# A change to a kernel

A Trainium2 kernel in raw Bass. Each change is traced through the code before it is run; then its result is given, and at the end why.

## The inputs

From the reference program:

~~~python
D_MODEL = 2048
BATCH = 1
SEQ = 256
DEPTH = 2
MIX_WIDTH = D_MODEL
N_MIXERS = 4
GROUP_WIDTH = MIX_WIDTH // N_MIXERS
FN_HEADS = 4
FN_HEAD_DIM = GROUP_WIDTH // FN_HEADS
S5_GROUP_CH = 16
S5_GROUPS = GROUP_WIDTH // S5_GROUP_CH
S5_STATE = 64
HEAD_DIM = 128
ATT_HEADS = GROUP_WIDTH // HEAD_DIM
KV_HEADS = ATT_HEADS // 2
Q_BLOCK = 128
GRID_W = 64
ROPE_THETA = 10000.0
AXIS_ROT_DIM = HEAD_DIM // 2
RW_HEAD_DIM = 64
RW_HEADS = GROUP_WIDTH // RW_HEAD_DIM
RW_DECAY_LORA = 32
RW_AICL_LORA = 32
RW_GATE_LORA = 96
RW_GN_EPS = 64e-5
PEER_HEADS = 8
PEER_KEY_DIM = 128
PEER_HALF = PEER_KEY_DIM // 2
PEER_N_KEYS = 128
PEER_EXPERTS = PEER_N_KEYS * PEER_N_KEYS
PEER_TOPK = 16
PEER_CHUNK = 128
NORM_EPS = 1e-6
COL_SIZES = (GROUP_WIDTH, GROUP_WIDTH, ATT_HEADS * HEAD_DIM, KV_HEADS * HEAD_DIM,
             KV_HEADS * HEAD_DIM, GROUP_WIDTH, GROUP_WIDTH, GROUP_WIDTH, GROUP_WIDTH)
PROJ_WIDTH = sum(COL_SIZES)
kernel_name = 'hymba_style_hybrid_encoder_peer'
~~~

The reference program's inputs, by name, type and shape:

~~~text
x: float32 [1, 256, 2048]
norm_mix: float32 [2, 2048]
w_in: float32 [2, 2048, 4096]
fourier_w: float32 [2, 512, 512]
s5_lam_re: float32 [2, 2, 32, 64]
s5_lam_im: float32 [2, 2, 32, 64]
s5_log_step: float32 [2, 2, 32]
s5_b_re: float32 [2, 2, 32, 64, 16]
s5_b_im: float32 [2, 2, 32, 64, 16]
s5_c_re: float32 [2, 2, 32, 16, 64]
s5_c_im: float32 [2, 2, 32, 16, 64]
s5_d: float32 [2, 32, 16]
s5_w_glu: float32 [2, 512, 512]
attn_q_norm: float32 [2, 128]
attn_k_norm: float32 [2, 128]
rwkv_mu: float32 [2, 4, 2, 512]
rwkv_w0: float32 [2, 2, 512]
rwkv_w1: float32 [2, 2, 512, 32]
rwkv_w2: float32 [2, 2, 32, 512]
rwkv_a0: float32 [2, 2, 512]
rwkv_a1: float32 [2, 2, 512, 32]
rwkv_a2: float32 [2, 2, 32, 512]
rwkv_g1: float32 [2, 512, 96]
rwkv_g2: float32 [2, 96, 512]
rwkv_k_k: float32 [2, 512]
rwkv_k_a: float32 [2, 512]
rwkv_r_k: float32 [2, 8, 64]
rwkv_ln_w: float32 [2, 512]
rwkv_ln_b: float32 [2, 512]
branch_norm: float32 [2, 2048]
w_out: float32 [2, 2048, 2048]
norm_ffn: float32 [2, 2048]
peer_w_query: float32 [2, 2048, 1024]
peer_sub_keys: float32 [2, 8, 2, 128, 64]
peer_u: float32 [2, 16384, 2048]
peer_v: float32 [2, 16384, 2048]
~~~

## The kernel

This version passes the check below. Parts that the changes do not touch are left out, as marked.

~~~python
import math
from contextlib import ExitStack
import numpy as np
import concourse.bass as bass
from concourse import mybir
P = 128
F32 = mybir.dt.float32
U32 = mybir.dt.uint32
ALU = mybir.AluOpType
ACT = mybir.ActivationFunctionType
AX = mybir.AxisListType
DEPTH, SEQ, D = 2, 256, 2048
TB = SEQ // P
KT = D // P
GW = 512
GT = GW // P
# ... lines 17 to 19 left out
HEAD = 128
SCALE = HEAD ** -0.5
S5P, S5C, S5G = 64, 16, 32
CH = 32
NCH = SEQ // CH
# ... lines 25 to 40 stand in the diff
                  ("r_k", 4), ("ln_w", 4), ("ln_b", 4), ("branch", 16), ("s5_d", 4), ("q_norm", 1), ("k_norm", 1)):
    ROWS[_name] = (sum(n for _, n in ROWS.values()), _n)
NROWS = sum(n for _, n in ROWS.values())
assert NROWS <= P
MIX_TABLES = ("rot", "cos", "sin", "dft_ch", "dft_seq")
def constants(mixing):
    p = np.arange(P)[:, None]
    q = np.arange(P)[None, :]
    parts = {"ident": p == q, "ones": np.ones((P, P)), "heads": p // RH == q // RH}
# ... lines 50 to 54 left out
    parts["cos"] = np.tile(np.cos(ang).T, (2, 1))
    parts["sin"] = np.tile(np.sin(ang).T, (2, 1))
# ... lines 57 to 60 left out
    parts["dft_seq"] = np.concatenate([np.cos(sq), -np.sin(sq)], 2).reshape(P, TB * 2 * SEQ)
    s16, s32 = p // 16 == q // 16, p // CH == q // CH
    parts["m16U"], parts["m16L"] = s16 & (q > p), s16 & (q < p)
    parts["mXU"], parts["mXL"] = s32 & ~s16 & (q > p), s32 & ~s16 & (q < p)
    parts["m32U"], parts["m32L"] = s32 & (q > p), s32 & (q < p)
# ... lines 66 to 71 stand in the diff
    parts["eps_kk"] = np.full((P, 1), 1e-12)
    parts["eps_gn"] = np.full((P, 1), 64e-5)
    parts = {k: v for k, v in parts.items() if (k in MIX_TABLES) == mixing}
    where, at = {}, 0
    for k, v in parts.items():
        where[k] = (at, at + v.shape[1])
        at += v.shape[1]
    return np.concatenate([np.asarray(v, np.float64) for v in parts.values()], 1).astype(np.float32), where
class Steps:
    def __init__(self, engine, own):
        self.engine, self.own, self.count = engine, own, {}
    def __call__(self, instruction, sem=None, wait=True):
        sem = self.own if sem is None else sem
        instruction.then_inc(sem, 1)
        self.count[sem.name] = self.count.get(sem.name, 0) + 1
        if wait:
            self.engine.wait_ge(sem, self.count[sem.name])
def build(nc, t, out):
    _, where = constants(False)
    whole = ExitStack()
    with whole:
        first_sem = []
        def sem(name):
            s = whole.enter_context(nc.semaphore(name))
            first_sem.append(s)
            return s
        def sb(stack, name, shape, dt=F32):
            return stack.enter_context(nc.sbuf_tensor(name, shape, dt))
        def ps(stack, name, shape, dt=F32):
            return stack.enter_context(nc.psum_tensor(name, shape, dt))
        x = sb(whole, "x", [P, TB, D])
# ... lines 103 to 121 stand in the diff
            ycT = sb(rw, "ycT", [P, 16, SEQ])
            low = nc.sbuf_base
            rwT = sb(rw, "rwT", [P, 16, SEQ])
            mix = ExitStack()
            mixT = sb(mix, "mixT", [P, 16, SEQ])
            mixers(nc, t, layer, sem, sb, ps, c, col, x, pcol, mus, mixT, rwT, ycT)
            mix.close()
            arena = sb(rw, "arena", [P, 9 * 1024])
            bank = ps(rw, "bank", [P, 8, 512])
            out_w = {"place": arena[:, 0:8192].rearrange("p (i k n) -> p i k n", i=2, k=HALF_K),
# ... lines 132 to 147 stand in the diff
                def _(sp):
                    for s in first_sem[kept:]:
                        sp.sem_clear(s)
        with nc.Block() as block:
            @block.sync
            def _(sp):
                sp.dma_start(out[0].rearrange("(b p) d -> p b d", p=P), x[:]).then_inc(stored, 16)
                sp.wait_ge(stored, 16)
# ... lines 156 to 161 left out
EL = 16
def mixers(nc, t, layer, sem, sb, ps, c, col, x, pcol, mus, mixT, rwT, ycT):
# ... lines 164 to 168 left out
    dve_own, act_own = sem("pj_dve"), sem("pj_act")
    raw_in, wglu_in, exp_ready, turn_mm, turn_out = [sem("s5_" + n) for n in ("raw_in", "wglu_in", "exp", "turn_mm",
                                                                             "turn_out")]
    table_ready, bu_mm, bu_used, x_ready, y_mm = [sem("s5_" + n) for n in ("table", "bu_mm", "bu_used", "x", "y_mm")]
    c_ready, pre_ready, gelu_ready, glu_mm, glu_out = [sem("s5_" + n) for n in ("c", "pre", "gelu", "glu_mm", "glu_out")]
    w_four_in, unit_mm, unit_out, sq_ready = sem("at_w_in"), sem("at_mm"), sem("at_out"), sem("at_sq")
    qn_ready, rope_ready, max_ready, exps_ready, prob_ready = [sem("at_" + n) for n in ("qn", "rope", "max", "exp", "prob")]
    with ExitStack() as st:
        _, table_at = constants(True)
        tables = sb(st, "mix_tables", [P, table_at["dft_seq"][1]])
        def mt(name, a=None, b=None):
            lo, hi = table_at[name]
            return tables[:, lo if a is None else lo + a:hi if b is None else lo + b]
        rows = sb(st, "pj_rows", [P, P])
# ... lines 183 to 186 left out
        hT = sb(st, "pj_hT", [P, KT, SEQ])
# ... lines 188 to 193 left out
        table = sb(st, "s5_table", [P, 2, 2, 1024])
# ... lines 195 to 198 left out
        bank = ps(st, "pj_bank", [P, 8, 512])
# ... lines 200 to 204 left out
        left = pieces_at(8)
        assert PARTS * left == PARTS_BEFORE + PARTS_BATCH * 8 and left == len(PIECES) - 3
        flat = lambda a: a.rearrange("p h n -> p (h n)")
# ... lines 208 to 223 left out
        with nc.Block() as block:
            def rows_load(engine, which):
                for name, src in which:
# ... lines 227 to 230 left out
                    engine.dma_start(rows[a:a + n, :], r.rearrange("(n p) -> n p", p=P)).then_inc(rows_in, 16)
            @block.sync
            def _(sp):
                rows_load(sp, ROW_SRC)
                for i, name in enumerate(("s5_lam_re", "s5_lam_im")):
                    sp.dma_start(srow[32 * i:32 * i + 32, :],
                                 t[name][layer].rearrange("d (g e) p -> (d g) (e p)", e=2)).then_inc(rows_in, 16)
                sp.dma_start(ls2[64:96, :], t["s5_log_step"][layer].rearrange("d (g e) -> (d g) e", e=2))\
                    .then_inc(rows_in, 16)
                for n, u in enumerate(PIECES):
                    if n == 2:
                        for i, name in enumerate(("s5_b_re", "s5_b_im")):
                            sp.dma_start(raw[:, i].rearrange("p (q h) -> p q h", q=32),
                                         t[name][layer].rearrange("d (g e) p h -> (e p) (d g) h", e=2)).then_inc(raw_in, 16)
                        for i, name in enumerate(("s5_c_re", "s5_c_im")):
                            sp.dma_start(raw[:, 2 + i].rearrange("p (q n) -> p q n", q=8),
                                         t[name][layer].rearrange("d (q g) h p -> (g h) (d q) p", q=GT)).then_inc(raw_in, 16)
# ... lines 248 to 259 left out
            def _(pe):
                mmul, tr = nc.tensor.matmul, nc.tensor.transpose
# ... lines 262 to 275 left out
                def parts(first, count):
# ... lines 277 to 291 left out
                for u in range(8):
# ... lines 293 to 295 left out
                    for q in range(4):
                        j = d * 4 + q
                        src = bexp[part][:, 4 * j:4 * j + 4, :].rearrange("p a b -> p (a b)") if which == 0 \
# ... lines 299 to 669 left out
    V, src = nc.vector, rwT[:, 4 * kind + i, :]
# ... lines 671 to 687 left out
        mm = nc.tensor.matmul(bank[:, out_bank(n) + b, :], ycT[:, kh * HALF_K + k, b * P:b * P + P], out_w["place"][:, i % 2, k, :],
                              start=(kh == 0 and k == 0), stop=(kh == 1 and k == HALF_K - 1), skip_group_check=True)
    if last == TB * HALF_K:
        mm.then_inc(out_w["used"], 1)
def rwkv(nc, t, layer, sem, sb, bank, c, col, mus, rwT, ycT, arena, out_w):
# ... lines 693 to 697 left out
    def at(events, i, name):
        return i * len(events) + events.index(name) + 1
# ... lines 700 to 703 left out
    state_mm, out_mm, state_ready, y_ready = sem("rw_state_mm"), sem("rw_out_mm"), sem("rw_state"), sem("rw_y_ready")
    norm_sq, norm_mm, norm_root = sem("rw_norm_sq"), sem("rw_norm_mm"), sem("rw_norm_root")
    stat_mm, root_ready, sqd_ready = sem("rw_stat_mm"), sem("rw_root"), sem("rw_sqd")
    dve_own, act_own, sq_d_ready = sem("rw_dve_own"), sem("rw_act_own"), sem("rw_sq_d")
    Q = 2 * GT
    with ExitStack() as st:
# ... lines 710 to 713 left out
        low = sb(st, "rw_low", [P, SEQ])
# ... lines 715 to 723 left out
        sr, sk, sv, kk = [sb(st, f"rw_{n}", [P, SEQ]) for n in ("sr", "sk", "sv", "kkn")]
        kq = sb(st, "rw_kq", [P, SEQ])
        kd, kb, Pc, IP, Pe, D1, BH, KH, wend, BTc = [sb(st, f"rw_{n}", [P, 2, SEQ]) for n in
                                                     ("kd", "kb", "pc", "ip", "pe", "d1", "bh", "kh", "wend", "btc")]
# ... lines 728 to 745 left out
        flat = lambda a: a.rearrange("p a s -> p (a s)")
# ... lines 747 to 750 left out
        with nc.Block() as block:
            @block.sync
            def _(sp):
                for d in range(2):
                    sp.dma_start(w1[:, :, 32 * d:32 * d + 32], t["rwkv_w1"][layer, d].rearrange("(k p) n -> p k n", p=P))\
                        .then_inc(w_in, 16)
                    sp.dma_start(w1[:, :, 64 + 32 * d:96 + 32 * d],
                                 t["rwkv_a1"][layer, d].rearrange("(k p) n -> p k n", p=P)).then_inc(w_in, 16)
                sp.dma_start(g1[:], t["rwkv_g1"][layer].rearrange("(k p) n -> p k n", p=P)).then_inc(w_in, 16)
                for d in range(2):
                    sp.dma_start(w2[32 * d:32 * d + 32, :], t["rwkv_w2"][layer, d]).then_inc(up_in, 16)
                    sp.dma_start(w2[64 + 32 * d:96 + 32 * d, :], t["rwkv_a2"][layer, d]).then_inc(up_in, 16)
                sp.dma_start(g2[:], t["rwkv_g2"][layer]).then_inc(up_in, 16)
                sp.wait_ge(pe_ev, at(PE_EV, GT - 1, "gh1"))
                for i in range(EARLY + 2):
                    if i >= 2:
                        sp.wait_ge(out_w["used"], i - 1)
                    out_piece(nc, t, layer, out_w, sp, i)
# ... lines 769 to 1035 left out
            def _(dve):
# ... lines 1037 to 1108 left out
                for i in range(GT):
# ... lines 1110 to 1124 left out
                            do(V.tensor_tensor(mats["W"][:, d], mats["NT"][:, d],
                                               c("ident").unsqueeze(1).to_broadcast([P, 4, P]), ALU.add), wait=False)
# ... lines 1127 to 1139 left out
                            do(V.tensor_tensor(jk(mats["W"], d), bank[:, (0 if name == "w4" else 4) + d, :],
                                               jk(mats["W"], d), ALU.add), dve_ev, wait=False)
# ... lines 1142 to 1165 left out
                    for d in range(2):
                        pe(f"gh{d}")
                        dst = G[:, ::-1, 2 * i + d, :] if d else G[:, :, 2 * i + d, :]
                        src = bank[:, 2:6, 0:256].rearrange("p q (b n) -> p b q n", b=TB)[:, :, :, 0:RH]
# ... lines 1170 to 1198 left out
                for k in range(12, KT):
                    do(V.scalar_tensor_tensor(ycT[:, k, :], ycT[:, k, :], col("branch", k), rstd_d[:], ALU.mult, ALU.mult),
                       wait=(k == KT - 1))
def query_piece(nc, t, layer, query, engine, h):
    engine.dma_start(query["w"][:, h % WRING], t["peer_w_query"][layer][:, h * P:(h + 1) * P]
                     .rearrange("(k p) n -> p k n", p=P)).then_inc(query["w_in"][h % WRING], 16)
def query_products(nc, query, bank, hT, h, first, last):
    for k in range(first, last):
        mm = nc.tensor.matmul(bank[:, h % 2, 0:SEQ], query["w"][:, h % WRING, k, :], hT[k // 4][:, k % 4, :], start=(k == 0),
                              stop=(k == KT - 1), skip_group_check=True)
    return mm
def route(nc, t, layer, sem, sb, bank, c, col, x, ycT, hT, query, out_w):
    small_in, x_added, turn_mm = sem("rt_small_in"), sem("rt_x"), sem("rt_turn_mm")
    sums_ready, sum_ready, rms_ready = sem("rt_sums"), sem("rt_sum"), sem("rt_rms")
    hT_ready, sk_mm, sk_out = sem("rt_hT"), sem("rt_sk_mm"), sem("rt_sk_out")
    dve_own, act_own = sem("rt_dve"), sem("rt_act")
    with ExitStack() as st:
        sk, skT, rms, squares = query["sk"], query["skT"], query["rms"], query["squares"]
        ssq = sb(st, "rt_ssq", [P, 2, 4])
        with nc.Block() as block:
            @block.sync
            def _(sp):
                sp.dma_start(sk[:], t["peer_sub_keys"][layer].rearrange("h e k d -> k h e d")).then_inc(small_in, 16)
                for i in range(EARLY + 2, len(OUT_PIECES)):
                    sp.wait_ge(out_w["used"], i - 1)
                    out_piece(nc, t, layer, out_w, sp, i)
                for h in range(WRING):
                    query_piece(nc, t, layer, query, sp, h)
            @block.tensor
            def _(pe):
                tr = nc.tensor.transpose
                def turn(g):
                    pe.wait_ge(x_added, 2 * g + 2)
# ... lines 1232 to 1236 left out
                for i in range(EARLY, len(OUT_PIECES)):
                    if i == len(OUT_PIECES) - 2:
                        pe.wait_ge(small_in, 16)
                        pe.wait_ge(x_added, 2)
# ... lines 1241 to 1250 left out
                pe.wait_ge(query["w_in"][0], 16)
# ... lines 1252 to 1257 left out
            def _(act):
                do = Steps(act, act_own)
                A = nc.scalar
                for g in range(4):
                    if g == 2:
                        act.wait_ge(sk_mm, 1)
                        for i in range(2):
                            do(A.copy(skT[:, 4 * i:4 * i + 4].rearrange("p h k -> p (h k)"), bank[:, 6 + i, :]), sk_out)
                    for b in range(TB):
                        act.wait_ge(x_added, 2 * g + b + 1)
                        do(A.activation(squares[:], x[:, b, g * GW:(g + 1) * GW], ACT.Square,
                                        accum_out=ssq[:, b, g:g + 1]), sums_ready)
                act.wait_ge(sum_ready, 1)
                do(A.activation(rms[:, 1], rms[:, 0], ACT.Sqrt, scale=1.0 / D, bias=c("eps")), rms_ready)
            @block.vector
            def _(dve):
                do = Steps(dve, dve_own)
                V = nc.vector
                def turned(g):
                    dve.wait_ge(turn_mm, g + 1)
                    a = 6 if g == 3 else out_bank(g)
                    do(V.tensor_tensor(hT[g].rearrange("p k (b s) -> p b k s", b=TB),
                                       bank[:, a:a + 2, :].rearrange("p b (k s) -> p b k s", k=4),
                                       col("norm_ffn", 4 * g, 4).unsqueeze(1).unsqueeze(3).to_broadcast([P, TB, 4, P]),
                                       ALU.mult), hT_ready)
                for g in range(4):
                    if g == 3:
                        turned(0)
                        turned(1)
                    dve.wait_ge(out_w["used"], 5 + g)
                    for b in range(TB):
                        xs = x[:, b, g * GW:(g + 1) * GW]
                        do(V.tensor_tensor(xs, bank[:, out_bank(g) + b, :], xs, ALU.add), x_added)
                turned(2)
                turned(3)
                dve.wait_ge(sums_ready, 8)
# ... lines 1294 to 1300 stand in the diff
    best_ready, exp_ready, picks_ready, picks_mm, picks_out = [sem("ex_" + n) for n in ("best", "exp", "picks", "picks_mm",
# ... lines 1302 to 1329 stand in the diff
                def u_tile(i, slot, free):
                    if free is not None:
                        sp.wait_ge(tile_mm, free)
                    sp.dma_start(ring[:, slot, :], t["peer_uT"][layer, i].rearrange("p k e -> p (k e)"))\
                        .then_inc(tile_in[slot], 16)
# ... lines 1335 to 1338 left out
                for h in range(WRING, PEER_H):
                    sp.wait_ge(q_mm, h - WRING + 1)
# ... lines 1341 to 1350 left out
                for i in range(ahead):
                    v_tile(i, (TILES + i) % SLOTS, TILES + i + 1 - SLOTS)
                with sp.Fori(0, (TILES - ahead) // SLOTS) as lap:
                    for e in range(SLOTS):
# ... lines 1355 to 1360 stand in the diff
                def scores(h):
                    pe.wait_ge(q_out, h + 1)
                    if h:
                        pe.wait_ge(score_out, 2 * h)
# ... lines 1365 to 1370 left out
                for h in range(PEER_H):
                    pe.wait_ge(query["w_in"][h % WRING], 16 * (h // WRING + 1))
                    query_products(nc, query, bank, hT, h, 0 if h else 12, KT).then_inc(q_mm, 1)
                    if h == 4:
# ... lines 1375 to 1377 left out
                        mm.then_inc(rms_mm, 1)
                    if h != 1:
                        scores(max(h - 1, 0))
                scores(PEER_H - 1)
                def tile(j):
# ... lines 1383 to 1434 stand in the diff
                def scores_out(h):
                    act.wait_ge(score_mm, h + 1)
                    for b in range(TB):
                        A.activation(score[:, b * PEER_H + h], bank[:, 2:4, b * P:b * P + P], ACT.Copy,
                                     scale=query["rms"][:, 2, b:b + 1]).then_inc(score_out, 1)
                for h in range(PEER_H):
                    act.wait_ge(q_mm, h + 1)
                    A.copy(qT[:, h % 2, :], bank[:, h % 2, 0:SEQ]).then_inc(q_out, 1)
                    if h != 1:
                        scores_out(max(h - 1, 0))
# ... lines 1445 to 1479 stand in the diff
                V = nc.vector
                def top16(values, out_v, out_i):
                    rest = left[:, 0:values.shape[-1]]
                    do(V.max(out_v[:, 0:8], values))
# ... lines 1484 to 1487 left out
                def find(b, h):
                    dve.wait_ge(score_out, 2 * h + 2)
                    for i in range(2):
                        top16(score[:, b * PEER_H + h, i, :], top_v[:, i, :], top_i[:, i, :])
                    do(V.tensor_copy(top_f[:], top_i[:]), wait=False)
                    two = [P, TOPK, TOPK]
                    do(V.tensor_tensor(cand[:], top_v[:, 0].unsqueeze(2).to_broadcast(two),
                                       top_v[:, 1].unsqueeze(1).to_broadcast(two), ALU.add))
                    raw = picks[:, b, 2, h, :]
                    top16(cand[:].rearrange("p i j -> p (i j)"), raw, pos[:])
                    do(V.tensor_scalar(half_u[:, 0], pos[:], 4, None, ALU.logical_shift_right), wait=False)
                    do(V.tensor_scalar(half_u[:, 1], pos[:], 15, None, ALU.bitwise_and))
                    do(V.tensor_copy(half_f[:], half_u[:]))
                    three = [P, 2, TOPK, TOPK]
                    do(V.tensor_tensor(hot[:], half_f[:].unsqueeze(3).to_broadcast(three),
                                       c("iota", 0, TOPK).unsqueeze(1).unsqueeze(1).to_broadcast(three), ALU.is_equal))
                    do(V.tensor_tensor(hot[:], hot[:], top_f[:].unsqueeze(2).to_broadcast(three), ALU.mult))
                    do(V.tensor_reduce(picks[:, b, 0:2, h, :], hot[:], AX.X, ALU.add))
                def over_best(b):
                    g = picks[:, b, 2]
                    do(V.tensor_tensor(best[:, b], g, g[:, :, 0:1].to_broadcast([P, PEER_H, TOPK]), ALU.subtract), best_ready,
# ... lines 1509 to 1519 stand in the diff
                        V.tensor_scalar(hot2[:, g % 2, i, :], c("iota"), picksT[:, 1, n:n + 1], None, ALU.is_equal)
# ... lines 1521 to 1569 stand in the diff
        "branch_norm", "w_out", "norm_ffn", "peer_w_query", "peer_sub_keys", "peer_u", "peer_v"]
def kernel(**inputs):
# ... lines 1572 to 1578 stand in the diff
    t = {n[3:]: nc.dram_tensor(n, a.shape, mybir.dt.from_np(a.dtype), kind="ExternalInput").ap() for n, a in arrays.items()}
    out = nc.dram_tensor("out_x", (1, SEQ, D), F32, kind="ExternalOutput").ap()
    build(nc, t, out)
    r = run_bass_kernel_spmd(nc, [arrays], core_ids=[0])
    return r.results[0]["out_x"]
~~~

## The check

Each version is built for the chip and then run in the instruction-level simulator with its race detector on. The run must end, and the outputs must be finite and agree with the reference within bounds. A version can fail by a data race, a semaphore race, a deadlock, NaN or inf, wrong values, a read of memory that it has not written, or a refusal by the build. The simulator fills memory that was never written with NaN and refuses most reads of bytes that still belong to an earlier tile.

## Change 1, to the kernel above

~~~diff
--- before.py
+++ after.py
@@ -25,16 +25,24 @@
 CPB = P // CH
 RH = 64
 PEER_H, KEYS, TOPK = 8, 128, 16
+EXPERTS = KEYS * KEYS
 HALF_K = 8
 WRING = 3
 TILES = KEYS
 SLOTS = 3
+RING = 4
+SET, SETS, STEPS = 32, 3, 32
+DENSE = SEQ - SET * SETS
+ROWS_IN = SETS * 2 * STEPS
 GROUP = 4
-GROUPS = SEQ // GROUP
-FIRST = 60
-A_BANKS = (4, 5, 6)
-G_BANKS = (7, 0, 1)
-OUT_BANKS = (0, 1, 2, 3, 7, 6, 4, 5)
+GROUPS = DENSE // GROUP
+FIRST = 64
+BEFORE = 30
+WIDEN_0, EXPS_1, WIDEN_1, FOLD_0 = 2, 16, 90, 114
+WIDEN_2, FOLD_1, FOLD_1_AT = 36, 80, 152
+A_BANKS = (4, 5, 3)
+G_BANKS = (0, 1, 2)
+OUT_BANKS = (0, 1, 2, 3, 4, 5)
 T_A, T_B, T_Q, T_K, T_V, T_R, T_RK, T_RV, T_RZ = 0, 4, 8, 12, 14, 16, 20, 24, 28
 ROWS = {}
 for _name, _n in (("norm_mix", 16), ("norm_ffn", 16), ("mu", 32), ("w0", 8), ("a0", 8), ("k_k", 4), ("k_a", 4),
@@ -66,6 +74,7 @@
     parts["m32Ui"], parts["m32Li"] = s32 & (q >= p), s32 & (q <= p)
     parts["ident64"] = (p % RH) == np.arange(RH)[None, :]
     parts["iota"] = np.tile(np.arange(KEYS)[None, :], (P, 1))
+    parts["fold"] = (p % SET) == np.arange(SET)[None, :]
     parts["even"] = (p // S5C) % 2 == 0
     parts["odd"] = (p // S5C) % 2 == 1
     parts["eps"] = np.full((P, 1), NORM_EPS)
@@ -103,19 +112,24 @@
         consts = sb(whole, "consts", [P, where["eps_gn"][1]])
         pcol = sb(whole, "pcol", [P, NROWS])
         mus = sb(whole, "mus", [P, 16])
+        layer_base = sb(whole, "layer_base", [P, 1])
         def c(name, a=None, b=None):
             lo, hi = where[name]
             return consts[:, lo if a is None else lo + a:hi if b is None else lo + b]
         def col(name, i=0, n=1):
             at = ROWS[name][0] + i
             return pcol[:, at:at + n]
-        loaded, stored = sem("loaded"), sem("stored")
+        loaded, base_set, stored = sem("loaded"), sem("base_set"), sem("stored")
         with nc.Block() as block:
             @block.sync
             def _(sp):
                 sp.dma_start(consts[:], t["consts"]).then_inc(loaded, 16)
                 sp.dma_start(x[:], t["x"][0].rearrange("(b p) d -> p b d", p=P)).then_inc(loaded, 16)
                 sp.wait_ge(loaded, 32)
+            @block.vector
+            def _(dve):
+                dve.memset(layer_base[:], 0.0).then_inc(base_set, 1)
+                dve.wait_ge(base_set, 1)
         kept = len(first_sem)
         with nc.Fori(0, DEPTH) as layer:
             rw = ExitStack()
@@ -132,16 +146,15 @@
                      "in": [sem(f"out_w_in{i}") for i in range(2)], "used": sem("out_w_used")}
             rwkv(nc, t, layer, sem, sb, bank, c, col, mus, rwT, ycT, arena, out_w)
             KB = 1024
-            W = nc.alloc_sbuf_tensor_at("ex_W", [P, TILES, SEQ], F32, offset=low)
-            under = sb(rw, "under_W", [P, (low + 128 * KB - nc.sbuf_base) // 4])
-            at = lambda name, shape, kb, dt=F32: nc.alloc_sbuf_tensor_at(name, shape, dt, offset=int(low + kb * KB))
-            query = {"w": at("query_w", [P, WRING, KT, P], 52), "skT": at("skT", [P, PEER_H, KEYS], 76),
-                     "sk": at("rt_sk", [P, PEER_H, 2, KEYS // 2], 80), "squares": at("rt_squares", [P, GW], 84),
+            W = nc.alloc_sbuf_tensor_at("ex_W", [P, TILES, DENSE], F32, offset=low)
+            sb(rw, "under_W", [P, (low + 80 * KB - nc.sbuf_base) // 4])
+            at = lambda name, shape, kb: nc.alloc_sbuf_tensor_at(name, shape, F32, offset=low + kb * KB)
+            query = {"w": at("query_w", [P, WRING, KT, P], 56), "skT": at("skT", [P, PEER_H, KEYS], 4),
+                     "sk": at("rt_sk", [P, PEER_H, 2, KEYS // 2], 0), "squares": at("rt_squares", [P, GW], 8),
                      "rms": sb(rw, "rms", [P, 3, TB]), "w_in": [sem(f"query_in{i}") for i in range(WRING)]}
-            score = at("score", [P, TB * PEER_H, 2, KEYS], 112)
             hT = [ycT[:, 4 * g:4 * g + 4] for g in range(4)]
             route(nc, t, layer, sem, sb, bank, c, col, x, ycT, hT, query, out_w)
-            experts(nc, t, layer, sem, sb, at, bank, c, x, hT, score, query, W)
+            experts(nc, t, layer, sem, sb, bank, c, x, hT, query, W, low, layer_base)
             rw.close()
             with nc.Block() as block:
                 @block.sync
@@ -1294,7 +1307,9 @@
                 do(V.tensor_reduce(rms[:, 0], ssq[:], AX.X, ALU.add), sum_ready)
                 dve.wait_ge(rms_ready, 1)
                 do(V.reciprocal(rms[:, 2], rms[:, 1]))
-def experts(nc, t, layer, sem, sb, at, bank, c, x, hT, score, query, W):
+def served(j):
+    return BEFORE + max(j - FIRST + 1, 0) * 9 // 10
+def experts(nc, t, layer, sem, sb, bank, c, x, hT, query, W, low, layer_base):
     q_mm, q_out, score_mm, score_out = [sem("ex_" + n) for n in ("q_mm", "q_out", "score_mm", "score_out")]
     rms_wide, rms_mm, h_scaled = sem("ex_rms_wide"), sem("ex_rms_mm"), sem("ex_h_scaled")
     tile_in, tile_mm, tile_out = [sem(f"ex_tile_in{i}") for i in range(SLOTS)], sem("ex_tile_mm"), sem("ex_tile_out")
@@ -1302,28 +1317,45 @@
                                                                                      "picks_out")]
     hot_ready, gates_mm, gates_put, gates_times, tile_times = [sem("ex_" + n) for n in ("hot", "gates_mm", "gates_put",
                                                                                       "gates_times", "tile_times")]
-    out_mm, x_added, dve_own = sem("ex_out_mm"), sem("ex_x_added"), sem("ex_dve")
+    four_ready, rows_ready, place_free, dots_ready, gelu_ready, sums_ready = [sem("ex_" + n) for n in ("four", "rows", "place_free", "dots",
+                                                                                          "gelu", "sums")]
+    row_in = [sem(f"ex_row_in{i}") for i in range(RING)]
+    wide_mm, wide_out, fold_mm, fold_added = [sem("ex_" + n) for n in ("wide_mm", "wide_out", "fold_mm", "fold_added")]
+    out_mm, out_out, back_mm, x_added, dve_own = [sem("ex_" + n) for n in ("out_mm", "out_out", "back_mm", "x_added", "dve")]
     with ExitStack() as st:
+        at = lambda name, shape, kb, dt=F32: nc.alloc_sbuf_tensor_at(name, shape, dt, offset=int(low + kb * 1024))
+        qT, wide = at("ex_qT", [P, 2, SEQ], 10), at("ex_rms_w", [P, TB, P], 12)
+        score = at("score", [P, TB * PEER_H, 2, KEYS], 40)
         ring = sb(st, "ex_tile", [P, SLOTS, KT * P])
-        picksT = sb(st, "ex_picksT", [P, 3, SEQ])
+        place = sb(st, "ex_row", [P, RING, D])
+        h_wide = sb(st, "ex_h_wide", [P, D])
+        four = sb(st, "ex_four", [P, 4, P])
+        scratch = nc.sbuf_base
+        sums = sb(st, "ex_sums", [P, D])
         hot1 = sb(st, "ex_hot1", [P, 2, GROUP, KEYS])
+        before_hot = nc.sbuf_base
         hot2 = sb(st, "ex_hot2", [P, 2, GROUP, KEYS])
-        act_w = sb(st, "ex_gelu", [P, 2, SEQ])
-        qT = at("ex_qT", [P, 2, SEQ], 86)
-        wide = at("ex_rms_w", [P, TB, P], 88)
-        left = at("ex_left", [P, 256], 90)
-        cand = at("ex_cand", [P, TOPK, TOPK], 91)
-        hot = at("ex_match", [P, 2, TOPK, TOPK], 92)
-        picks = at("ex_picks", [P, TB, 3, PEER_H, TOPK], 94)
-        small = 97
-        top_v = at("ex_top_v", [P, 2, TOPK], small)
-        top_i = at("ex_top_i", [P, 2, TOPK], small + 0.125, U32)
-        top_f = at("ex_top_f", [P, 2, TOPK], small + 0.25)
-        pos = at("ex_pos", [P, TOPK], small + 0.375, U32)
-        half_u = at("ex_half_u", [P, 2, TOPK], small + 0.5, U32)
-        half_f = at("ex_half_f", [P, 2, TOPK], small + 0.625)
-        best = at("ex_best", [P, TB, PEER_H, TOPK], 99)
-        total = at("ex_total", [P, TB, 2, PEER_H], small + 0.75)
+        act_w = sb(st, "ex_gelu", [P, 2, DENSE])
+        picksT = sb(st, "ex_picksT", [P, 3, DENSE])
+        rows = sb(st, "ex_rows", [P, SETS, STEPS], U32)
+        share_w = sb(st, "ex_share", [P, SETS, STEPS])
+        dot, dot_gelu = sb(st, "ex_dot", [P, STEPS]), sb(st, "ex_dot_gelu", [P, STEPS])
+        weight = sb(st, "ex_weight", [P, STEPS])
+        over = lambda name, shape, kb, dt=F32: nc.alloc_sbuf_tensor_at(name, shape, dt, offset=int(scratch + kb * 1024))
+        left, cand = over("ex_left", [P, 256], 0), over("ex_cand", [P, TOPK, TOPK], 1)
+        hot = over("ex_match", [P, 2, TOPK, TOPK], 2)
+        rows_f = over("ex_rows_f", [P, PEER_H, TOPK], 4)
+        top_v = over("ex_top_v", [P, 2, TOPK], 5)
+        top_i = over("ex_top_i", [P, 2, TOPK], 5.125, U32)
+        top_f = over("ex_top_f", [P, 2, TOPK], 5.25)
+        pos = over("ex_pos", [P, TOPK], 5.375, U32)
+        half_u = over("ex_half_u", [P, 2, TOPK], 5.5, U32)
+        half_f = over("ex_half_f", [P, 2, TOPK], 5.625)
+        total = over("ex_total", [P, TB, 2, PEER_H], 5.75)
+        picks = nc.alloc_sbuf_tensor_at("ex_picks", [P, TB, 3, PEER_H, TOPK], F32, offset=before_hot)
+        best = nc.alloc_sbuf_tensor_at("ex_best", [P, TB, PEER_H, TOPK], F32, offset=before_hot + 3072)
+        outT = W[:, 0:KT, :]
+        tables = [t[n].rearrange("l e d -> (l e) d") for n in ("peer_u", "peer_v")]
         with nc.Block() as block:
             @block.sync
             def _(sp):
@@ -1355,6 +1387,17 @@
                         v_tile(lap * SLOTS + (ahead + e), e, lap * SLOTS + (TILES + ahead + e + 1 - SLOTS))
                 for i in range(ahead + (TILES - ahead) // SLOTS * SLOTS, TILES):
                     v_tile(i, (TILES + i) % SLOTS, TILES + i + 1 - SLOTS)
+            @block.gpsimd
+            def _(pool):
+                pool.wait_ge(rows_ready, SETS * 4)
+                for n in range(ROWS_IN):
+                    s, table, step = n // (2 * STEPS), n // STEPS % 2, n % STEPS
+                    if n >= RING:
+                        pool.wait_ge(place_free, n - RING + 1)
+                    nc.gpsimd.indirect_dma_start(
+                        out=place[:, n % RING, :], out_offset=None, in_=tables[table][:, :],
+                        in_offset=bass.IndirectOffsetOnAxis(ap=rows[:, s, step:step + 1], axis=0))\
+                        .then_inc(row_in[n % RING], 16)
             @block.tensor
             def _(pe):
                 mmul, tr = nc.tensor.matmul, nc.tensor.transpose
@@ -1383,52 +1426,96 @@
                     pe.wait_ge(tile_in[j % SLOTS], 16 * (j // SLOTS + 1))
                     if j >= len(A_BANKS):
                         pe.wait_ge(tile_out, j - len(A_BANKS) + 1)
-                    o = bank[:, A_BANKS[j % len(A_BANKS)], 0:SEQ]
+                    elif j == 2:
+                        pe.wait_ge(score_out, TB * PEER_H)
+                    o = bank[:, A_BANKS[j % len(A_BANKS)], 0:DENSE]
                     for k in range(KT):
                         if j == 0 and k % 4 == 0:
                             pe.wait_ge(h_scaled, k // 4 + 1)
-                        mm = mmul(o, ring[:, j % SLOTS, k * P:k * P + P], hT[k // 4][:, k % 4, :], start=(k == 0),
+                        mm = mmul(o, ring[:, j % SLOTS, k * P:k * P + P], hT[k // 4][:, k % 4, 0:DENSE], start=(k == 0),
                                   stop=(k == KT - 1))
                     mm.then_inc(tile_mm, 1)
                 def gates(g):
                     pe.wait_ge(hot_ready, g + 1)
                     if g >= len(G_BANKS):
                         pe.wait_ge(gates_times, g - len(G_BANKS) + 1)
-                        pe.wait_ge(gates_put, g - len(G_BANKS) + 1)
                     for i in range(GROUP):
                         mm = mmul(bank[:, G_BANKS[g % len(G_BANKS)], i * KEYS:i * KEYS + KEYS], hot2[:, g % 2, i, :],
                                   hot1[:, g % 2, i, :], start=(i == 0), stop=True, skip_group_check=True)
                     mm.then_inc(gates_mm, 1)
+                def widen(s, g):
+                    pe.wait_ge(four_ready, 4 * s + g + 1)
+                    if g >= 2:
+                        pe.wait_ge(wide_out, 4 * s + g - 1)
+                    elif s == 1:
+                        pe.wait_ge(*((picks_out, 1), (wide_out, 4))[g])
+                    elif s == 2:
+                        pe.wait_ge(fold_added, 3 + g)
+                    for k in range(4):
+                        mm = tr(bank[:, 6 + g % 2, k * P:k * P + P], four[:, k, :], c("ident"))
+                    mm.then_inc(wide_mm, 1)
+                def fold(s, n):
+                    pe.wait_ge(sums_ready, s + 1)
+                    r = slice(SET * (s + 1), SET * (s + 2))
+                    if n >= 2:
+                        pe.wait_ge(fold_added, 4 * s + n - 1)
+                    elif s < 2:
+                        pe.wait_ge(wide_out, (7, 11)[s] + n)
+                    else:
+                        pe.wait_ge(fold_added, 7 + n)
+                    mmul(bank[r, 6 + n % 2, :], c("fold"), sums[:, n * GW:n * GW + GW], start=True, stop=True)\
+                        .then_inc(fold_mm, 1)
                 for j in range(TILES):
+                    if 0 <= j - WIDEN_0 < 4:
+                        widen(0, j - WIDEN_0)
                     if j == FIRST - 2:
                         pe.wait_ge(picks_ready, TB)
+                        pe.wait_ge(wide_out, 3)
                         for i in range(3):
                             for b in range(TB):
-                                mm = tr(bank[:, 2 + i // 2, (i % 2 * TB + b) * P:(i % 2 * TB + b + 1) * P],
-                                        picks[:, b, i].rearrange("p h k -> p (h k)"), c("ident"))
+                                n = min(P, DENSE - b * P)
+                                mm = tr(bank[:, 6, i * DENSE + b * P:i * DENSE + b * P + n],
+                                        picks[0:n, b, i].rearrange("p h k -> p (h k)"), c("ident")[0:n, 0:n])
                         mm.then_inc(picks_mm, 1)
                     if 0 <= j - FIRST < GROUPS:
                         gates(j - FIRST)
+                    if 0 <= j - WIDEN_1 < 4:
+                        widen(1, j - WIDEN_1)
+                    if 0 <= j - FOLD_0 < 4:
+                        fold(0, j - FOLD_0)
                     tile(j)
-                pe.wait_ge(picks_out, 2)
                 pe.wait_ge(gates_times, GROUPS)
-                pe.wait_ge(gates_put, GROUPS)
                 for j in range(TILES):
                     i = TILES + j
                     pe.wait_ge(tile_in[i % SLOTS], 16 * (i // SLOTS + 1))
                     if j >= FIRST:
                         pe.wait_ge(tile_times, j - FIRST + 1)
-                    for b in range(TB):
-                        for n in range(4):
-                            at_ = OUT_BANKS[4 * b + n]
-                            if j == 0 and at_ in A_BANKS:
-                                pe.wait_ge(tile_out, TILES)
-                            mm = mmul(bank[:, at_, :], W[:, j, b * P:b * P + P], ring[:, i % SLOTS, n * GW:n * GW + GW],
-                                      start=(j == 0), stop=(j == TILES - 1))
-                            if j == TILES - 1:
-                                mm.then_inc(out_mm, 1)
+                    if 0 <= j - WIDEN_2 < 4:
+                        widen(2, j - WIDEN_2)
+                    if j - FOLD_1 in (0, 2, 4, 6):
+                        fold(1, (j - FOLD_1) // 2)
+                    for m in range(KT):
+                        at_, lo = OUT_BANKS[m // 3], m % 3 * DENSE
+                        if j == 0 and m % 3 == 0 and at_ in A_BANKS:
+                            pe.wait_ge(tile_out, TILES)
+                        mm = mmul(bank[:, at_, lo:lo + DENSE], ring[:, i % SLOTS, m * P:m * P + P], W[:, j, :],
+                                  start=(j == 0 and m % 3 == 0), stop=(j == TILES - 1), skip_group_check=True)
+                        if j == TILES - 1 and (m % 3 == 2 or m == KT - 1):
+                            mm.then_inc(out_mm, 1)
                     if j < TILES - 1:
                         mm.then_inc(tile_mm, 1)
+                for n in range(4):
+                    fold(2, n)
+                for n in range(2 * 4):
+                    g, b = divmod(n, 2)
+                    count = min(P, DENSE - b * P)
+                    pe.wait_ge(out_out, max((4 * g + 3) // 3, n % 6 if n < 6 else 0) + 1)
+                    if n >= 6:
+                        pe.wait_ge(x_added, n - 5)
+                    for k in range(4):
+                        mm = tr(bank[0:count, OUT_BANKS[n % 6], k * P:k * P + P], outT[:, 4 * g + k, b * P:b * P + count],
+                                c("ident"))
+                    mm.then_inc(back_mm, 1)
             @block.scalar
             def _(act):
                 A = nc.scalar
@@ -1445,35 +1532,66 @@
                 scores_out(PEER_H - 1)
                 def tile(j):
                     act.wait_ge(tile_mm, j + 1)
-                    a = bank[:, A_BANKS[j % len(A_BANKS)], 0:SEQ]
-                    n = min(max(j - FIRST + 1, 0) * GROUP, SEQ)
+                    a = bank[:, A_BANKS[j % len(A_BANKS)], 0:DENSE]
+                    n = min(max(j - FIRST + 1, 0) * GROUP, DENSE)
                     if n:
                         if j >= FIRST + 2:
                             act.wait_ge(tile_times, j - FIRST - 1)
                         last = A.activation(act_w[:, j % 2, 0:n], a[:, 0:n], ACT.Gelu)
-                    if n < SEQ:
-                        last = A.activation(W[:, j, n:SEQ], a[:, n:SEQ], ACT.Gelu)
+                    if n < DENSE:
+                        last = A.activation(W[:, j, n:DENSE], a[:, n:DENSE], ACT.Gelu)
                     last.then_inc(tile_out, 1)
                 def exps(b):
-                    act.wait_ge(best_ready, b + 1)
+                    act.wait_ge(best_ready, 2 - b)
                     A.activation(picks[:, b, 2].rearrange("p h k -> p (h k)"), best[:, b].rearrange("p h k -> p (h k)"),
                                  ACT.Exp).then_inc(exp_ready, 1)
+                def four_times(s, g):
+                    a = DENSE + SET * s
+                    A.copy(four[:].rearrange("p k (q s) -> p k q s", q=4),
+                           hT[g][:, :, a:a + SET].unsqueeze(2).to_broadcast([P, 4, 4, SET])).then_inc(four_ready, 1)
+                def widened(s, g):
+                    if s and g == 0:
+                        act.wait_ge(dots_ready, s)
+                    act.wait_ge(wide_mm, 4 * s + g + 1)
+                    A.copy(h_wide[:, g * GW:g * GW + GW], bank[:, 6 + g % 2, :]).then_inc(wide_out, 1)
+                    if g < 3:
+                        four_times(s, g + 1)
+                def weigh(s):
+                    act.wait_ge(dots_ready, s + 1)
+                    A.activation(dot_gelu[:], dot[:], ACT.Gelu).then_inc(gelu_ready, 1)
                 for j in range(TILES):
-                    if j == FIRST // 2:
+                    if j == EXPS_1:
+                        exps(1)
+                    if j == FIRST - 4:
                         exps(0)
                     if j == FIRST - 2:
-                        exps(1)
                         act.wait_ge(picks_mm, 1)
-                        for i in range(2):
-                            n = 2 - i
-                            A.copy(picksT[:, 2 * i:2 * i + n].rearrange("p a s -> p (a s)"), bank[:, 2 + i, 0:n * SEQ])\
-                                .then_inc(picks_out, 1)
+                        A.copy(picksT[:].rearrange("p a s -> p (a s)"), bank[:, 6, 0:3 * DENSE]).then_inc(picks_out, 1)
                     g = j - FIRST
                     if 0 <= g < GROUPS:
                         act.wait_ge(gates_mm, g + 1)
                         src = bank[:, G_BANKS[g % len(G_BANKS)], :].rearrange("p (c e) -> p e c", c=GROUP)
                         A.copy(W[:, j:TILES, GROUP * g:GROUP * g + GROUP], src[:, j:TILES, :]).then_inc(gates_put, 1)
+                    for s, first in enumerate((WIDEN_0, WIDEN_1)):
+                        if j == first - 1:
+                            if s == 0:
+                                act.wait_ge(h_scaled, 4)
+                            four_times(s, 0)
+                        if 0 <= j - first < 4:
+                            widened(s, j - first)
                     tile(j)
+                    if served(j - 1) < STEPS <= served(j):
+                        weigh(0)
+                weigh(1)
+                four_times(2, 0)
+                for g in range(4):
+                    widened(2, g)
+                weigh(2)
+                for i in range(6):
+                    act.wait_ge(out_mm, i + 1)
+                    n = min(3, KT - 3 * i)
+                    A.copy(outT[:, 3 * i:3 * i + n, :].rearrange("p a s -> p (a s)"), bank[:, OUT_BANKS[i], 0:n * DENSE])\
+                        .then_inc(out_out, 1)
             @block.vector
             def _(dve):
                 do = Steps(dve, dve_own)
@@ -1509,11 +1627,26 @@
                        wait=False)
                 def share(b):
                     g = picks[:, b, 2]
-                    dve.wait_ge(exp_ready, b + 1)
+                    dve.wait_ge(exp_ready, 2 - b)
                     do(V.tensor_reduce(total[:, b, 0], g, AX.X, ALU.add))
                     do(V.reciprocal(total[:, b, 1], total[:, b, 0]))
                     do(V.tensor_tensor(g, g, total[:, b, 1].unsqueeze(2).to_broadcast([P, PEER_H, TOPK]), ALU.mult),
-                       picks_ready, wait=False)
+                       picks_ready)
+                own = lambda s: slice(SET * (s + 1), SET * (s + 2))
+                quarter = lambda q: slice(SET * q, SET * q + SET)
+                def rows_of():
+                    do(V.scalar_tensor_tensor(rows_f[:], picks[:, 1, 0], float(KEYS), picks[:, 1, 1], ALU.mult, ALU.add))
+                    flat = rows_f[:].rearrange("p h k -> p (h k)")
+                    for s in range(SETS):
+                        for q in range(4):
+                            V.tensor_scalar(rows[quarter(q), s, :], flat[own(s), STEPS * q:STEPS * q + STEPS],
+                                            layer_base[own(s), :], None, ALU.add).then_inc(rows_ready, 1)
+                def shares_of():
+                    flat = picks[:, 1, 2].rearrange("p h k -> p (h k)")
+                    for s in range(SETS):
+                        for q in range(4):
+                            do(V.tensor_copy(share_w[quarter(q), s, :], flat[own(s), STEPS * q:STEPS * q + STEPS]),
+                               wait=(s == SETS - 1 and q == 3))
                 def one_hot(g):
                     for i in range(GROUP):
                         n = GROUP * g + i
@@ -1521,49 +1654,92 @@
                         mm = V.tensor_scalar(hot1[:, g % 2, i, :], c("iota"), picksT[:, 0, n:n + 1],
                                              picksT[:, 2, n:n + 1], ALU.is_equal, ALU.mult)
                     mm.then_inc(hot_ready, 1)
+                def serve(n):
+                    s, table, step = n // (2 * STEPS), n // STEPS % 2, n % STEPS
+                    row = place[:, n % RING, :]
+                    if step == 0 and table == 0:
+                        dve.wait_ge(wide_out, 4 * s + 4)
+                    if step == 0 and table == 1:
+                        dve.wait_ge(gelu_ready, s + 1)
+                        do(V.tensor_tensor(weight[:], dot_gelu[:], share_w[:, s, :], ALU.mult))
+                        if s:
+                            dve.wait_ge(fold_mm, 4 * s)
+                    dve.wait_ge(row_in[n % RING], 16 * (n // RING + 1))
+                    if table == 0:
+                        V.tensor_tensor_reduce(out=row, in0=row, in1=h_wide[:], scale=1.0, scalar=0.0, op0=ALU.mult,
+                                               op1=ALU.add, accum_out=dot[:, step:step + 1]).then_inc(place_free, 1)
+                    elif step == 0:
+                        V.tensor_scalar(sums[:], row, weight[:, 0:1], None, ALU.mult).then_inc(place_free, 1)
+                    else:
+                        dve.wait_ge(place_free, n)
+                        V.scalar_tensor_tensor(sums[:], row, weight[:, step:step + 1], sums[:], ALU.mult, ALU.add)\
+                            .then_inc(place_free, 1)
+                    if step == STEPS - 1:
+                        dve.wait_ge(place_free, n + 1)
+                        dve.sem_inc(sums_ready if table else dots_ready, 1)
+                def fold_add(s, n):
+                    dve.wait_ge(fold_mm, 4 * s + n + 1)
+                    xs = x[own(s), 1, n * GW:n * GW + GW]
+                    V.tensor_tensor(xs, bank[own(s), 6 + n % 2, :], xs, ALU.add).then_inc(fold_added, 1)
                 for b in range(TB):
                     do(V.tensor_copy(wide[:, b, :], query["rms"][:, 2, b:b + 1].to_broadcast([P, P])),
                        rms_wide if b else None, wait=False)
-                find(0, 0)
-                dve.wait_ge(rms_mm, 1)
-                dve.wait_ge(q_mm, PEER_H)
-                for g in range(4):
-                    do(V.tensor_tensor(hT[g], hT[g], bank[:, 7, 0:SEQ].unsqueeze(1).to_broadcast([P, 4, SEQ]), ALU.mult),
-                       h_scaled, wait=False)
-                for h in range(1, PEER_H):
-                    find(0, h)
-                over_best(0)
                 for h in range(PEER_H):
                     find(1, h)
+                    if h == 4:
+                        dve.wait_ge(rms_mm, 1)
+                        dve.wait_ge(q_mm, PEER_H)
+                        for g in range(4):
+                            do(V.tensor_tensor(hT[g], hT[g], bank[:, 7, 0:SEQ].unsqueeze(1).to_broadcast([P, 4, SEQ]),
+                                               ALU.mult), h_scaled, wait=False)
+                over_best(1)
+                rows_of()
+                for h in range(PEER_H):
+                    find(0, h)
                     if h == 3:
-                        share(0)
-                over_best(1)
-                share(1)
-                dve.wait_ge(picks_out, 2)
+                        share(1)
+                        shares_of()
+                    for n in range(2 * h, 2 * h + 2):
+                        serve(n)
+                over_best(0)
+                for n in range(2 * PEER_H, served(FIRST - 1)):
+                    serve(n)
+                share(0)
+                dve.wait_ge(picks_out, 1)
                 one_hot(0)
                 one_hot(1)
-                def tile(j):
-                    n = min((j - FIRST + 1) * GROUP, SEQ)
+                for j in range(FIRST, TILES):
+                    g = j - FIRST
+                    if 0 <= j - FOLD_0 < 4:
+                        fold_add(0, j - FOLD_0)
+                    if g < GROUPS:
+                        dve.wait_ge(gates_put, g + 1)
+                        dve.wait_ge(tile_out, j)
+                        src = bank[:, G_BANKS[g % len(G_BANKS)], :].rearrange("p (c e) -> p e c", c=GROUP)
+                        w = W[:, 0:j, GROUP * g:GROUP * g + GROUP]
+                        V.tensor_tensor(w, w, src[:, 0:j, :], ALU.mult).then_inc(gates_times, 1)
+                    n = min((g + 1) * GROUP, DENSE)
                     dve.wait_ge(tile_out, j + 1)
                     V.tensor_tensor(W[:, j, 0:n], W[:, j, 0:n], act_w[:, j % 2, 0:n], ALU.mult).then_inc(tile_times, 1)
-                for g in range(GROUPS):
-                    j = FIRST + g
-                    dve.wait_ge(gates_put, g + 1)
-                    dve.wait_ge(tile_out, j)
-                    src = bank[:, G_BANKS[g % len(G_BANKS)], :].rearrange("p (c e) -> p e c", c=GROUP)
-                    w = W[:, 0:j, GROUP * g:GROUP * g + GROUP]
-                    V.tensor_tensor(w, w, src[:, 0:j, :], ALU.mult).then_inc(gates_times, 1)
-                    tile(j)
                     if g + 2 < GROUPS:
                         one_hot(g + 2)
-                for j in range(FIRST + GROUPS, TILES):
-                    tile(j)
-                for b in range(TB):
-                    for n in range(4):
-                        dve.wait_ge(out_mm, 4 * b + n + 1)
-                        xs = x[:, b, n * GW:n * GW + GW]
-                        do(V.tensor_tensor(xs, bank[:, OUT_BANKS[4 * b + n], :], xs, ALU.add), x_added, wait=False)
-                dve.wait_ge(x_added, 2 * 4)
+                    for n in range(served(j - 1), served(j)):
+                        serve(n)
+                for n in range(served(TILES - 1), ROWS_IN):
+                    if n - FOLD_1_AT in (0, 2, 4, 6):
+                        fold_add(1, (n - FOLD_1_AT) // 2)
+                    serve(n)
+                for n in range(4):
+                    fold_add(2, n)
+                for n in range(2 * 4):
+                    g, b = divmod(n, 2)
+                    count = min(P, DENSE - b * P)
+                    dve.wait_ge(back_mm, n + 1)
+                    xs = x[0:count, b, g * GW:g * GW + GW]
+                    V.tensor_tensor(xs, bank[0:count, OUT_BANKS[n % 6], :], xs, ALU.add).then_inc(x_added, 1)
+                V.tensor_scalar(layer_base[:], layer_base[:], float(EXPERTS), None, ALU.add).then_inc(x_added, 1)
+                dve.wait_ge(x_added, 2 * 4 + 1)
+                dve.wait_ge(fold_added, 4 * SETS)
 _INS = ["x", "norm_mix", "w_in", "fourier_w", "s5_lam_re", "s5_lam_im", "s5_log_step", "s5_b_re", "s5_b_im", "s5_c_re",
         "s5_c_im", "s5_d", "s5_w_glu", "attn_q_norm", "attn_k_norm", "rwkv_mu", "rwkv_w0", "rwkv_w1", "rwkv_w2", "rwkv_a0",
         "rwkv_a1", "rwkv_a2", "rwkv_g1", "rwkv_g2", "rwkv_k_k", "rwkv_k_a", "rwkv_r_k", "rwkv_ln_w", "rwkv_ln_b",
@@ -1572,7 +1748,7 @@
     import concourse.bacc as bacc
     from concourse.bass_utils import run_bass_kernel_spmd
     nc = bacc.Bacc("TRN2", target_bir_lowering=False, num_devices=1)
-    arrays = {f"in_{n}": np.ascontiguousarray(inputs[n]) for n in _INS if n != "peer_u"}
+    arrays = {f"in_{n}": np.ascontiguousarray(inputs[n]) for n in _INS}
     u = np.asarray(inputs["peer_u"]).reshape(DEPTH, TILES, KEYS, KT, P)
     arrays["in_peer_uT"] = np.ascontiguousarray(u.transpose(0, 1, 4, 3, 2))
     arrays["in_consts"], arrays["in_mix_tables"] = constants(False)[0], constants(True)[0]
~~~

### Trace

1. Hunks in order.
 - Constants: RING, SET, SETS, DENSE=160, GROUPS=40, FIRST=64, new bank tuples.
 - New const column block `fold`; new `layer_base` with `base_set`.
 - W shrinks to [P,128,160]; the `at` overlays move; `under_W` ends at low+80 KB.
 - `experts` gains semaphores, `place`, `h_wide`, `four`, `sums`, `rows` and overlays.
 - gpsimd gets a gather loop.
 - tensor gets `widen`, `fold`, a transposed output and back transposes.
 - scalar gets `four_times`, `widened`, `weigh` and outT copies.
 - vector gets `rows_of`, `shares_of`, `serve`, `fold_add`, and finds b=1 first.
 - `peer_u` becomes an input.

2. SBUF total.
 - Const columns: 384+768+256+64+128+32+5=1637, so 6548 B. With x 16384, pcol 488, mus 64, layer_base 4 and ycT 16384, low is about 39872.
 - W adds 81920, giving 121792; rms adds 24.
 - Experts: 24576+32768+8192+2048+8192+4096+4096+1280+1920+384+384+384=88320.
 - The sum is 210136, against about 212,800. The experts phase fits by about 2,700 B, with small padding to spare. Const columns in the unseen lines cannot be counted.

3. Do the overlays inside W collide?
 - KB from low: sk 0–4, skT 4–8, squares 8–10, qT 10–12, wide 12–13, score 40–56, query w 56–80. The arena spans 16–52 with its output pieces at 16–48.
 - During route only sk, skT, squares and query w are live beside the pieces, and all are disjoint from them. Score starts in experts, after route's block.
 - W tile j sits at 640·j. Tile 0 covers sk, but scalar tile(0) waits `tile_mm` 1, which is after every `scores` on the tensor queue. Tile 64 starts at 40960 B, exactly score. Scalar at j=62 waits `picks_mm`, which needs `picks_ready` 2, which follows all `find` calls. No live bytes are overwritten.

4. Overlays on `sums` and `hot2`.
 - left through total end at 5.875 KB of the 8 KB sums. The first sums write is `serve(32)`. served(63)=30, so only n<30 runs before `share(0)`, the last user of total.
 - picks 3072 + best 1024 = 4096, exactly hot2. `one_hot(0)` follows `dve.wait_ge(picks_out, 1)`, which follows the transposes. Both exps ran before that too.

5. Row indices. `rows_of` forms key0·128+key1+layer_base, at most 32767, exact in fp32. Source partitions 32(s+1) hold tokens 160+32s, and the scalar `layer_base[own(s), :]` starts in the same quadrant as the input, so the two-quadrant hazard is absent. Twelve increments meet `pool.wait_ge(rows_ready, SETS * 4)`. The table view "(l e) d" matches the +16384 added each layer, and that add is waited by `x_added` 9. `base_set` is below `kept`, hence not cleared.

6. Gather ring.
 - n=0..3 go straight in; n=4 waits `place_free` 1; n=191 waits 188. The vector engine waits `row_in[n % RING]` at 16·(n//4+1), and a slot never has two DMAs in flight, so the Trainium skill's warning in "DMA: Bandwidth & Descriptors" about a shared semaphore in flight does not bite.
 - `tensor_tensor_reduce` writes its product back into row before place_free rises, so the next DMA is ordered after that write.
 - In the sums chain, step≥1 does `wait_ge(place_free, n)`, which means all n earlier serves have completed. `weight` is made by a waited `do`.

7. `widen` for set 0.
 - Scalar at j=1 waits `h_scaled` 4 and writes four (1). Tensor at j=2 waits four_ready 1 and writes bank 6; scalar at j=2 copies it and writes four again only after wide_mm 1.
 - g=1 uses bank 7, whose reader was the h scaling, and tile(0) waited `h_scaled` 4. g=2 waits wide_out 1.
 - Picks at j=62 use bank 6 after wide_out 3; 3·160=480 columns fit. Set 1: g=0 waits picks_out, g=1 waits wide_out 4. Set 2 waits fold_added 3 and 4, the reads of banks 6 and 7 by fold 0.

8. Other banks. Tile 2 uses bank 3 and waits score_out 16; that also clears bank 2 before gates. Is removing the `gates_put` wait safe? `gates_times` g+1 is raised by an op issued after the vector engine waited gates_put g+1, so the order carries through.

9. `served` against `weigh`. served(65)=31, served(66)=32: scalar weigh(0) comes after tile(66), and vector serves n=31 in j=66 after tile_out 67, so neither blocks. served(67)=33 lets serve(32) wait gelu_ready 1. serve(64) runs at j=102, after widened(1,3) at j=93. served(127)=87, the remainder following the loop.

10. Can the tail deadlock?
 - serve 87..95 gives dots_ready 2, then weigh(1), four_times(2,0), and the tensor's widen(2,0) at second-phase j=36, which needs gates_times 40 and tile_out 128. So wide_out 12 comes and serve(128) goes.
 - fold(1,0) at j=80 waits sums_ready 2 (n=127) and wide_out 11. fold_add(1,·) runs at n=152,154,156,158. fold(1,3) waits fold_added 6, met at n=154. serve(160) waits fold_mm 8, already possible. fold(2) waits fold_added 7, 8, then 9, 10. No cycle.

11. Early part. exps(1) at j=16 waits best_ready 1, which over_best(1) gives first; exps(0) at 60 waits 2, after serve(0..15), which needs wide_out 4 from scalar j=5. share(0) needs exp_ready 2, and picks_ready 2 frees tensor j=62. Consistent.

12. Are sums and dot protected between sets? serve(96) waits fold_mm 4 before overwriting sums. dot is rewritten at n=64 after gelu_ready 1. h_wide is rewritten after dots_ready s, which is raised only after `place_free` n+1.

13. Output accumulation. Three 160-column groups share a bank. Start is set only at j=0, m%3==0, which matches the Trainium skill on PSUM: one start per bank clears the bits, and the other columns then overwrite. Banks 3, 4, 5 wait tile_out 128; banks 0–2 are covered by gates_times 40. There are six out_mm increments, m=2,5,8,11,14,15. outT covers W tiles 0..15, last read long before j=127.

14. Back transposes. g=0 needs chunks 0..3 and waits out_out 2; n=5 waits 6; g=3 waits 6; n=6,7 wait x_added 1 and 2 for banks 0 and 1. b=1 has 32 tokens on partitions 0..31, while fold adds cover 32..127, so x is covered once. Fold outputs start at 32, 64, 96, which the Trainium skill's TensorE page lists as legal column tiles. `fold` sums the four quarters, and each quarter holds 32 of the 128 picks.

15. W values. At g=0, j=64, tiles 0..63 multiply by gates and tile 64 takes them via act_w; tiles 103 and up take all 160 columns through act_w. act_w reuse at j=66 waits tile_times 1. Correct.

16. Weighing. No fault was found. What remains is the thin space margin, the unseen semaphore total, and whether the builder accepts `tensor_tensor_reduce` in place and the `sem_inc` calls. The riskiest new access is the `sums` write over the find scratch and under fold's reads, closed by served(63)=30 and `dve.wait_ge(fold_mm, 4 * s)`. The forecast is a pass.

Verdict before the run: it passes the check (chance of passing: 79 in 100).

### Result

The version deadlocked.

~~~text
DeadlockException: Deadlock detected!
simulate(): machine quiescent with 12 timeline(s) still parked — deadlock:
  The program has branches, so an instruction said to be still to come may never run.
  Core 0: PL is stuck at I-5299 (DMACopy, kernel.py:1397): it waits for descriptor-ring space: Sem217 is 448 and must be >= 1216.
  Core 0: DVE is stuck at I-12864 (EventSemaphore, just before kernel.py:1675): ex_row_in1 (Sem217) is 448 and must be >= 464. PL I-4853 (DMACopy, kernel.py:1397) adds 16 on each pass of its loop, and PL is stuck in that loop at I-5299; 47 more instructions would add to it.
  Core 0: SP is stuck at I-13351 (FusedRegOps, just before kernel.py:1369): ex_tile_mm (Sem198) is 208 and must be >= 209. PE I-58
~~~

## Trying a fix

The pool is parked on descriptor-ring space: `ex_row_in1` holds 448 and 1216 is wanted. Each layer puts ROWS_IN/RING = 48 gathers on a slot, so one pass adds 48·16 = 768, and 1216 = 768 + 448. The ring therefore counts the semaphore across both layers, while `sp.sem_clear(s)` over `first_sem[kept:]` zeroes it between them. In layer 1 all 28 gathers issued on slot 1 (up to n=109) had landed, yet the wanted count cannot come. The vector engine's 464 is n=113, the gather not issued; the cut message's rest follows. The change set this off by creating `row_in` inside `experts`, above `kept`. The repair tried here keeps all four counts uncleared and makes the consumer's waits cumulative. A later clear would break the same count.

~~~diff
--- before.py
+++ after.py
@@ -121,4 +121,5 @@
             return pcol[:, at:at + n]
         loaded, base_set, stored = sem("loaded"), sem("base_set"), sem("stored")
+        row_in = [sem(f"ex_row_in{i}") for i in range(RING)]
         with nc.Block() as block:
             @block.sync
@@ -155,5 +156,5 @@
             hT = [ycT[:, 4 * g:4 * g + 4] for g in range(4)]
             route(nc, t, layer, sem, sb, bank, c, col, x, ycT, hT, query, out_w)
-            experts(nc, t, layer, sem, sb, bank, c, x, hT, query, W, low, layer_base)
+            experts(nc, t, layer, sem, sb, bank, c, x, hT, query, W, low, layer_base, row_in)
             rw.close()
             with nc.Block() as block:
@@ -1310,5 +1311,5 @@
 def served(j):
     return BEFORE + max(j - FIRST + 1, 0) * 9 // 10
-def experts(nc, t, layer, sem, sb, bank, c, x, hT, query, W, low, layer_base):
+def experts(nc, t, layer, sem, sb, bank, c, x, hT, query, W, low, layer_base, row_in):
     q_mm, q_out, score_mm, score_out = [sem("ex_" + n) for n in ("q_mm", "q_out", "score_mm", "score_out")]
     rms_wide, rms_mm, h_scaled = sem("ex_rms_wide"), sem("ex_rms_mm"), sem("ex_h_scaled")
@@ -1320,5 +1321,4 @@
     four_ready, rows_ready, place_free, dots_ready, gelu_ready, sums_ready = [sem("ex_" + n) for n in ("four", "rows", "place_free", "dots",
                                                                                           "gelu", "sums")]
-    row_in = [sem(f"ex_row_in{i}") for i in range(RING)]
     wide_mm, wide_out, fold_mm, fold_added = [sem("ex_" + n) for n in ("wide_mm", "wide_out", "fold_mm", "fold_added")]
     out_mm, out_out, back_mm, x_added, dve_own = [sem("ex_" + n) for n in ("out_mm", "out_out", "back_mm", "x_added", "dve")]
@@ -1665,5 +1665,5 @@
                         if s:
                             dve.wait_ge(fold_mm, 4 * s)
-                    dve.wait_ge(row_in[n % RING], 16 * (n // RING + 1))
+                    dve.wait_ge(row_in[n % RING], layer * (16 * (ROWS_IN // RING)) + 16 * (n // RING + 1))
                     if table == 0:
                         V.tensor_tensor_reduce(out=row, in0=row, in1=h_wide[:], scale=1.0, scalar=0.0, op0=ALU.mult,
~~~

The four semaphores now lie below `kept`, so layer 1 starts at 768 and reaches the 1216 that the ring wants; each slot ends at 1536. The vector wait adds 768 times `layer`, so it still names the gather of its own pass. No semaphore or SBUF byte is added. The new risk is 192 register-valued waits on the vector engine, a form printed only for `lap` on the sync engine, and any fault later in layer 1. A pass is likely. Chance of passing: 77 in 100.

The patched version passed the check.

The pass bears out that the clear of the `row_in` counts between the layers was the fault, since the ring-space waits are met once the counts are kept, and it shows that register-valued waits on the vector engine build and run; the patched version was not run on a chip. The patch cures the fault and gives up no overlap and no part of the change. The printed lines show no other Pool-queue DMA that needs the same repair.

## Why change 1 failed

The rule comes from the message. A gather on the Pool queue may first wait for descriptor-ring space, and that wait reads the completion semaphore of an earlier gather against a total that a clear does not reset. Before the change the printed lines issued no gather from the Pool queue, so clearing every semaphore above `kept` met no such total. If the built program carries that wait, a chip would hang too; the run does not show how a chip tracks ring space, so harm there is unclear.

The trace in hindsight. Step 6 went wrong. It checked only one layer: "n=191 waits 188" and `row_in[n % RING]` at 16·(n//4+1). It took `place_free` to be the one thing holding the Pool queue, and never asked what the clear does to semaphores attached to gathers. Step 10's "No cycle" inherited that gap.

Step 5 used the deciding line, noting that `base_set` lies "below `kept`, hence not cleared", but did not apply it to `row_in`. The printed code showed `row_in` built in `experts`, a body traced once under `nc.Fori(0, DEPTH)`, `sp.sem_clear(s)` after it, and 192 new Pool-queue gathers. Step 16 listed the space margin, the semaphore total and builder acceptance as what remained, and omitted this.

The `served` values in step 9 recount correctly, and so does step 2's sum for `experts`. The patched version passed with both left as they were.

To carry over. When a change adds Pool-queue DMAs inside a device loop, check whether their completion semaphores are cleared between passes: the ring-space wait counts them cumulatively, so keep them out of the clear and offset the consumer's waits by the pass.
